# A change to a kernel

A Trainium2 kernel in raw Bass. Each change is traced through the code before it is run; then its result is given, and at the end why.

## The inputs

From the reference program:

~~~python
D_MODEL = 1024
BATCH = 1
SEQ = 512
DEPTH = 1
RET_HEADS = 4
RET_QK_DIM = 128
RET_V_DIM = 256
MLSTM_HEADS = 4
MLSTM_QK_DIM = 128
MLSTM_V_DIM = 256
CONV_WIDTH = 4
CHUNK = 128
ROPE_BASE = 10000.0
N_GROUPS = 4
EXPERTS_PER_GROUP = 8
N_EXPERTS = N_GROUPS * EXPERTS_PER_GROUP
TOP_K = 2
D_EXPERT = 512
MOE_BLOCK = 128
NORM_EPS = 1e-6
RET_QK = RET_HEADS * RET_QK_DIM
RET_V = RET_HEADS * RET_V_DIM
M_QK = MLSTM_HEADS * MLSTM_QK_DIM
M_V = MLSTM_HEADS * MLSTM_V_DIM
IN_SPLITS = (RET_QK, RET_QK, RET_V, RET_V, M_QK, M_QK, M_V, M_V, MLSTM_HEADS, MLSTM_HEADS, D_MODEL, D_MODEL)
D_IN = RET_QK * 2 + RET_V * 2 + M_QK * 2 + M_V * 2 + MLSTM_HEADS * 2 + D_MODEL * 2
kernel_name = "hybrid_retention_mlstm_hmoe"
_drawn_inputs = setup_inputs
def setup_inputs(seed: int = 0) -> dict:
    key = jax.random.key(seed)
    ks = jax.random.split(key, 24)
    L, D = DEPTH, D_MODEL
    def nrm(k, shape, scale):
        return jax.random.normal(k, shape, jnp.float32) * scale
    return {
        "x": nrm(ks[0], (BATCH, SEQ, D), 1.0),
        "norm_mix_w": 1.0 + nrm(ks[1], (L, D), 0.02),
        "w_in": nrm(ks[2], (L, D, D_IN), D ** -0.5),
        "ret_gn_w": 1.0 + nrm(ks[3], (L, RET_V), 0.02),
        "w_ret_branch": nrm(ks[4], (L, RET_V, D), RET_V ** -0.5),
        "mlstm_conv_w": nrm(ks[5], (L, CONV_WIDTH, 1, 2 * M_QK), CONV_WIDTH ** -0.5),
        "mlstm_conv_b": nrm(ks[6], (L, 2 * M_QK), 0.01),
        "b_igate": nrm(ks[7], (L, MLSTM_HEADS), 0.1),
        "b_fgate": jnp.linspace(3.0, 6.0, MLSTM_HEADS, dtype=jnp.float32)[None, :] + nrm(ks[8], (L, MLSTM_HEADS), 0.1),
        "mlstm_gn_w": 1.0 + nrm(ks[9], (L, M_V), 0.02),
        "w_mlstm_branch": nrm(ks[10], (L, M_V, D), M_V ** -0.5),
        "w_out": nrm(ks[11], (L, D, D), D ** -0.5),
        "norm_ffn_w": 1.0 + nrm(ks[12], (L, D), 0.02),
        "w_group": nrm(ks[13], (L, D, N_GROUPS), D ** -0.5),
        "b_group": nrm(ks[14], (L, N_GROUPS), 0.01),
        "w_expert_router": nrm(ks[15], (L, D, N_EXPERTS), D ** -0.5),
        "b_expert_router": nrm(ks[16], (L, N_EXPERTS), 0.01),
        "w_gate": nrm(ks[17], (L, N_EXPERTS, D, D_EXPERT), D ** -0.5),
        "w_up": nrm(ks[18], (L, N_EXPERTS, D, D_EXPERT), D ** -0.5),
        "w_down": nrm(ks[19], (L, N_EXPERTS, D_EXPERT, D), D_EXPERT ** -0.5),
        "norm_final_w": 1.0 + nrm(ks[20], (D,), 0.02),
    }
def setup_inputs(seed=0):
    import zlib
    import numpy as np
    out = dict(_drawn_inputs(seed))
    spreads = {}
    factors = {'ret_gn_w': 16.858,
     'mlstm_conv_b': 4.263,
     'b_igate': 64.0,
     'mlstm_gn_w': 10.724,
     'b_group': 16.979,
     'b_expert_router': 14.912,
     'norm_final_w': 8.726,
     'norm_ffn_w': 5.019}
    for name, (base, spread) in spreads.items():
        noise = np.random.default_rng([zlib.crc32(name.encode()), seed]).standard_normal(out[name].shape)
        drawn = base * np.exp(spread * noise) if base else spread * noise
        out[name] = jnp.asarray(drawn.astype(out[name].dtype))
    for name, factor in factors.items():
        out[name] = (out[name] * factor).astype(out[name].dtype)
    return out
~~~

## The kernel

This version passes the check below. Parts that the changes do not touch are left out, as marked.

~~~python
import concourse.bass as bass
from concourse import mybir
from contextlib import ExitStack
F32 = mybir.dt.float32
F32R = mybir.dt.float32r
F16 = mybir.dt.float16
I32 = mybir.dt.int32
ALU = mybir.AluOpType
ACT = mybir.ActivationFunctionType
AX = mybir.AxisListType
P = 128
T = 512
D = 1024
TT = T // P
KD = D // P
H = 4
DK = 128
DV = 256
# ... lines 19 to 31 left out
B_RQ, B_RK, B_RV, B_MQ, B_MK, B_MV, B_RG, B_GR, B_GM, B_MO, B_WR, B_WM, B_WO = 0, 1, 2, 4, 5, 6, 8, 10, 12, 14, 16, 18, 20
# ... lines 33 to 67 left out
def hybrid_block(nc, x, norm_mix_w, w_in, ret_gn_w, w_ret, conv_w, conv_b, b_i, b_f, mlstm_gn_w, w_mlstm, w_out,
                 norm_ffn_w, w_group, b_group, w_router, b_router, w_gate, w_up, w_down, norm_final_w, consts, out):
    ctx = ExitStack()
    with ctx:
# ... lines 72 to 74 left out
        def sem(name):
            return ctx.enter_context(nc.semaphore(name))
# ... lines 77 to 83 left out
        rkn = at("rkn", 56, [P, TT, 512])
# ... lines 85 to 96 left out
        selh = at("selh", 92.25, [H, H * P])
        rsg = at("rsg", 80, [P, 4, 512])
        mrg = at("mrg", 80, [P, KD, T])
        raw_moe = [at(f"raw_moe{s}", k, [P, 4, 512]) for s, k in
                   enumerate([64, 72, 0, 8, 16, 24, 80, 88, 32, 40, 48, 56, 96, 104, 112, 120, 144.5, 152.5])]
# ... lines 102 to 107 left out
        h2T = at("h2T", 144.5, [P, KD, T])
        irow = at("irow", 160.5, [P, T])
# ... lines 110 to 114 left out
        grow = at("grow", 174.5, [H, 5, T])
        gbc = at("gbc", 184.5, [P, H, T])
        mqT = at("mqT", 168.5, [P, H, T])
        mkT = at("mkT", 176.5, [P, H, T])
        sgm = at("sgm", 168.5, [P, KD, T])
# ... lines 120 to 124 left out
        hot = at("hot", 182.5, [P, T], F32R)
# ... lines 126 to 135 left out
        def small(name, shape, dt=F32):
            n = 1
            for s in shape[1:]:
                n *= s
            t = at(name, Small.top, shape, dt)
            Small.top += -(-n * 4 // 32) * 32 / KB
            return t
        vrow = at("vrow", 188.5, [64, P])
        wgr = at("wgr", 189, [P, KD, 2 * H])
        vcol = small("vcol", [P, 64])
        bif = small("bif", [H, 2])
        stat = small("stat", [P, 4, 16])
        rret = small("rret", [P, 16])
# ... lines 149 to 154 stand in the diff
        over = Small.top - 2 * P * 4 / KB
        wk = small("wk", [P, 2, P])
        what = at("what", over, [P, 2, TT, NE], F16)
        lg = at("lg", over + 1, [P, TT, 36])
        iot = at("iot", 188.5, [P, CAP])
        at16 = at("at16", 188.75, [P, 2, TT, CAP], F16)
        slotw = small("slotw", [P, 2, TT])
        cnt = small("cnt", [1, 2], I32)
        tok_tab = small("tok_tab", [P, PAIRS], I32)
        slot_tab = small("slot_tab", [P, PAIRS, 3])
        now = small("now", [P, 3])
        nwc = small("nwc", [P, KD])
        pos = small("pos", [P, 2, TT])
        tok_now = small("tok_now", [P, 1], I32)
        onesq = small("onesq", [P, P])
        ones16 = at("ones16", Small.top, [P, P], F16)
        before16 = at("before16", Small.top + 0.25, [P, P], F16)
        hot16 = at("hot16", Small.top + 0.5, [P, TT * NE], F16)
        rsq = small("rsq", [P, DV])
        assert base + Small.top * KB <= nc.sbuf_usable_end, (base + Small.top * KB, nc.sbuf_usable_end)
# ... lines 175 to 180 stand in the diff
        raw_in = [sem(f"raw_in{s}") for s in range(MIX_RAW)]
        moe_in = [sem(f"moe_in{s}") for s in range(MOE_RAW)]
        wh_ok, wl_ok = sem("heads_ready"), sem("tails_ready")
        pair_used = sem("pairs_used")
        full = [sem(f"bank_full{i}") for i in range(4)]
        free = [sem(f"bank_free{i}") for i in range(4)]
        v_own, a_own, p_own = sem("vector_own"), sem("scalar_own"), sem("pool_own")
        sq_ok, var_ok, root_ok = sem("squares"), sem("variance"), sem("root")
        vT, vC, zero_ok = sem("vectors_turned"), sem("vector_columns"), sem("memsets")
        xs_ok = [sem("x_scaled_even"), sem("x_scaled_odd")]
        at_ok = sem("slots_ready")
        it_ok, wrt_ok = sem("slot_numbers_ready"), sem("router_weights_ready")
        hT_ps, hTh_ok, hTl_ok = sem("h_turned"), sem("h_heads"), sem("h_tails")
        gwh_ok, gwl_ok, g_ps, grow_a = sem("gate_w_heads"), sem("gate_w_tails"), sem("gates_in_psum"), sem("gate_rows_copied")
# ... lines 195 to 202 stand in the diff
        conv_a, conv_v, conv_s, mqk_ok, wq_ok = (sem(n) for n in (
            "conv_first_tap", "conv_taps", "conv_sigmoid", "mqk_ready", "weighted_q_ready"))
        m_s, m_st, m_wk, m_o, m_rc, m_C, m_h = (sem(n) for n in (
            "ml_scores", "ml_weighted", "ml_keys", "ml_products", "ml_denominator", "ml_state", "ml_out"))
        rg_s, ret_ok, mo_v, hm_ok = sem("rgate_sigmoid"), sem("ret_gated"), sem("ml_gated"), sem("ml_normed")
        tr_ps, tr_h, tr_l = sem("out_turned"), sem("out_heads"), sem("out_tails")
        mg_ok, mgh_ok, mgl_ok = sem("merged"), sem("merged_heads"), sem("merged_tails")
        h2T_ps, h2T_v, h2T_a = (sem(n) for n in ("stream_turned", "turned_by_vector", "turned_by_scalar"))
        lg_ps, e1_in, e1_ok, e2_in, e2_ok, hot_in, pos_ps, hot_ok, tab_ps, tab_ok, cnt_ok = (sem(n) for n in (
            "logits", "group_exponents", "group_exps", "expert_exponents", "expert_exps", "routed", "positions",
            "one_hot_ready", "table_in_psum", "table_ready", "counts_ready"))
        gat, ww_ok, wt_ps, wt_ok, tok_c, now_ok = (sem(n) for n in (
            "gathered", "weights_by_expert", "weights_in_psum", "weight_table_ready", "token_column", "pair_columns"))
        xT_ps, xT_ok, first_used = sem("pair_x_turned"), sem("pair_x_copied"), sem("first_chunks_used")
        g_f, u_f, y_f = sem("gate_full"), sem("up_full"), [sem("y_full_left"), sem("y_full_right")]
        sg_ok, q_ok, h_ok, ht_ps, hf_ok = (sem(n) for n in ("gate_sigmoid", "silu_ready", "inner_ready", "inner_turned", "inner_copied"))
        yh_ok, yl_ok, oh_ok, c_ps, c_add = (sem(n) for n in ("y_heads", "y_tails", "token_hot", "combined", "combined_added"))
        fc_ps, fadd, fin_ok, out_in = (sem(n) for n in ("last_combined", "last_added", "out_ready", "out_stored"))
        pe_past, pool_past, sp_past = sem("tensor_past_waits"), sem("pool_past_waits"), sem("sync_past_waits")
# ... lines 222 to 241 left out
        def _(sp):
            for t in range(TT):
                sp.dma_start(xt[:, t, :], x[0][t * P:(t + 1) * P, :]).then_inc(x_in[t], 16)
            sp.dma_start(kc[:, :], consts[:, 0:K_SELH]).then_inc(c_in, 16)
            sp.dma_start(selh[:, :], consts[0:H, K_SELH:K_END]).then_inc(c_in, 16)
# ... lines 247 to 268 left out
            for n in range(MIX_RAW, 2 * BLOCKS):
                if n == 2 * B_WM + 2:
# ... lines 271 to 277 left out
                    sp.dma_start(brt[:, 0:NG], b_group[0:1, :].to_broadcast([P, NG])).then_inc(br_in, 16)
                    sp.dma_start(brt[:, NG:36], b_router[0:1, :].to_broadcast([P, NE])).then_inc(br_in, 16)
# ... lines 280 to 329 left out
            sp.dma_start(wfin, norm_final_w.rearrange("(a d) -> a d", a=1).to_broadcast([P, D])).then_inc(wf_in, 16)
# ... lines 331 to 335 left out
            most = sp.value_load(cnt[0:1, 0:1], min_val=0, max_val=T)
# ... lines 337 to 347 left out
        def _(pe):
            def turn(o, i, k=P):
                return nc.tensor.transpose(o, i, kc[0:k, K_IDENT:K_IDENT + k])
            pe.wait_ge(c_in, 32)
            pe.wait_ge(v_in, 80)
            turn(cb[:, 3, 0:64], vrow[:, :], 64).then_inc(vT, 1)
            for t in range(TT):
# ... lines 355 to 357 left out
                for k in range(KD):
                    m = turn((pj, cb)[k // 4][:, k % 4, t * P:(t + 1) * P], xs0[:, t, k * P:(k + 1) * P])
                    if t == TT - 1:
                        m.then_inc(hT_ps, 1)
            def mix_half(b, j, half, ah, al):
                s = j % RING
# ... lines 364 to 370 stand in the diff
                    cols = slice(i * P, (i + 1) * P)
                    for kk in range(2):
                        k = 2 * j + kk
# ... lines 374 to 377 left out
                        for n, (lhsT, rhs) in enumerate(ops):
# ... lines 379 to 381 left out
                    elif i == 3:
                        m.then_inc(pair_used, 1)
            def ret_scores(c, h):
                i, cs = 4 * c + h, slice(c * P, (c + 1) * P)
# ... lines 386 to 392 stand in the diff
            def ret_products(c, h):
                i, cs, hv = 4 * c + h, slice(c * P, (c + 1) * P), slice(h * DV, (h + 1) * DV)
                pe.wait_ge(r_st, i + 1)
                m = nc.tensor.matmul(cb[:, i % 2, P:P + DV], st[:, i % 2, :], rvo[:, c, hv], start=True, stop=c == 0)
                if c > 0:
                    pe.wait_ge(r_R, i - 3)
                    m = nc.tensor.matmul(cb[:, i % 2, P:P + DV], rqT[:, h, cs], Rst[:, h, :], start=False, stop=True)
                if c < TT - 1:
                    if i >= 2:
                        pe.wait_ge(r_R, i - 1)
                    m = nc.tensor.matmul(cb[:, 2 + i % 2, 0:DV], rkn[:, c, h * P:(h + 1) * P], rvo[:, c, hv], start=True, stop=True)
                m.then_inc(r_o, 1)
            def ml_scores(c, h):
                i, cs = 4 * c + h, slice(c * P, (c + 1) * P)
# ... lines 407 to 410 left out
                elif i >= 2:
                    pe.wait_ge(m_h, i - 1)
                    pe.wait_ge(m_C, min(i - 1, 12))
                nc.tensor.matmul(cb[:, i % 2, 0:P], mkT[:, h, cs], mqT[:, h, cs], start=True, stop=True)
                turn(cb[:, 2 + i % 2, 0:P], mkT[:, h, cs]).then_inc(m_s, 1)
            def ml_products(c, h):
                i, cs = 4 * c + h, slice(c * P, (c + 1) * P)
                pe.wait_ge(m_st, i + 1)
                m = nc.tensor.matmul(cb[:, i % 2, P:P + DA], st[:, i % 2, :], mva[:, c, h, :], start=True, stop=c == 0)
                if c > 0:
                    pe.wait_ge(m_C, i - 3)
                    pe.wait_ge(wq_ok, H)
                    m = nc.tensor.matmul(cb[:, i % 2, P:P + DA], gbc[:, h, cs], Cst[:, h, :], start=False, stop=True)
# ... lines 424 to 427 left out
            def turn_out(n, src):
# ... lines 429 to 431 left out
                elif n >= 4:
                    pe.wait_ge(tr_l, n - 3)
                if n in (8, 12):
                    pe.wait_ge(hm_ok, (n - 4) // 4)
# ... lines 436 to 441 stand in the diff
                    pe.wait_ge(gwl_ok, 2)
                    for k in range(KD):
# ... lines 444 to 460 stand in the diff
                    pe.wait_ge(tr_l, 2 * KD)
                for j in range(4):
                    if b == B_WO:
# ... lines 464 to 467 left out
                    if B_RG <= b < B_GM:
                        ml_scores(b - B_RG, j)
                    if b in (B_GM, B_GM + 1):
# ... lines 471 to 476 stand in the diff
                        if j == 3:
                            pe.wait_ge(grow_a, 2)
# ... lines 479 to 495 stand in the diff
                        ml_products(b - B_RG, j)
            def turn_stream(t):
                pe.wait_ge(free[t], BLOCKS)
                for half in range(2):
                    bank = cb[:, 2 * t + half, :] if t < 2 else pj[:, 2 * t + half - TT, :]
                    for k in range(4):
                        m = turn(bank[:, k * P:(k + 1) * P], x2[:, t, 512 * half + k:512 * (half + 1):4])
# ... lines 503 to 524 left out
            def turn_x(N, part):
# ... lines 526 to 528 left out
                for k in range(4):
                    m = turn(cb[:, part, k * P:(k + 1) * P], xg[:, 512 * part + k:512 * (part + 1):4])
# ... lines 531 to 583 left out
            def last_pair(r):
                n = PAIRS - 1
                N = r * PAIRS + n
# ... lines 587 to 596 left out
            def moe_round(r):
# ... lines 598 to 628 left out
                def pair(i, n):
                    N = N0 + i * LOOP_PAIRS + n
# ... lines 631 to 650 left out
            most = pe.value_load(cnt[0:1, 0:1], min_val=0, max_val=T)
# ... lines 652 to 656 left out
            N = extra * PAIRS + (PAIRS - 1)
# ... lines 658 to 667 left out
        def _(act):
            chain = [0]
            def own(ins):
                chain[0] += 1
                ins.then_inc(a_own, 1)
                act.wait_ge(a_own, chain[0])
            def mix_head(q):
                n = q // 2
                act.wait_ge(raw_in[n % MIX_RAW], 16 * (n // MIX_RAW + 1))
                if q >= RING:
                    wait_mix_pair(act, q - RING)
                nc.scalar.activation(wh[:, q % RING, :, :], raw_mix[n % MIX_RAW][:, 2 * (q % 2):2 * (q % 2) + 2, :], ACT.Copy).then_inc(wh_ok, 1)
# ... lines 680 to 685 stand in the diff
            root(0, TT)
            act.wait_ge(v_own, RSTD_STEPS)
            for t in (1, 3):
                nc.scalar.activation(xs0[:, t, :], xt[:, t, :], ACT.Copy, scale=stat[:, 2, t:t + 1]).then_inc(xs_ok[1], 1)
# ... lines 690 to 698 left out
            act.wait_ge(zero_ok, 3)
            for a in range(2):
                nc.scalar.activation(wgh[:, :, 32 * a:32 * a + H], wgr[:, :, H * a:H * a + H], ACT.Copy).then_inc(gwh_ok, 1)
            def bank_copy(b, i, dst):
                act.wait_ge(full[i], b + 1)
                nc.scalar.activation(dst, pj[:, i, :], ACT.Copy).then_inc(free[i], 1)
            def ret_output(i):
# ... lines 706 to 710 left out
                nc.scalar.activation(rvo[:, c, h * DV:(h + 1) * DV], cb[:, i % 2, P:P + DV], ACT.Copy).then_inc(r_out, 1)
            def ml_output(i):
                c, h = divmod(i, 4)
                act.wait_ge(m_rc, i + 1)
                nc.scalar.activation(mva[:, c, h, 0:DV], cb[:, i % 2, P:P + DV], ACT.Copy, scale=rden[:, i % 2:i % 2 + 1]).then_inc(m_h, 1)
# ... lines 716 to 720 left out
            for b in range(BLOCKS + 1):
                p = b - 1
                for i in range(4):
                    if p == B_RQ:
                        bank_copy(p, i, rqn[:, i, :])
                    if p == B_RK:
                        bank_copy(p, i, rkn[:, i, :])
                    if p in (B_RV, B_RV + 1):
                        bank_copy(p, i, rvo[:, i, 512 * (p - B_RV):512 * (p - B_RV + 1)])
                    if p in (B_MQ, B_MK):
                        if p == B_MQ and i == 0:
                            act.wait_ge(zero_ok, 3)
# ... lines 733 to 735 left out
                    if p in (B_MV, B_MV + 1):
                        h0 = 2 * (p - B_MV)
                        act.wait_ge(full[i], p + 1)
                        nc.scalar.activation(mva[:, i, h0:h0 + 2, 0:DV], pj[:, i, :].rearrange("p (h v) -> p h v", h=2), ACT.Copy).then_inc(free[i], 1)
# ... lines 740 to 759 left out
                    if p in (B_WM, B_WM + 1):
# ... lines 761 to 764 left out
                        nc.scalar.activation(mrgTh[:, ct, :], mrg[:, ct, :], ACT.Copy).then_inc(mgh_ok, 1)
                if b == BLOCKS:
                    break
                if b == B_RV:
                    act.wait_ge(g_ps, 1)
                    nc.scalar.activation(grow[:, 0, :], cb[0:H, 3, :], ACT.Identity, bias=bif[:, 0:1]).then_inc(grow_a, 1)
                    nc.scalar.activation(grow[:, 1, :], cb[32:32 + H, 3, :], ACT.Copy).then_inc(grow_a, 1)
                    act.wait_ge(f_abs, 1)
                    own(nc.scalar.activation(grow[:, 2, :], grow[:, 2, :], ACT.Exp, scale=-1.0))
                    nc.scalar.activation(grow[:, 2, :], grow[:, 2, :], ACT.Ln, bias=1.0).then_inc(f_log, 1)
                if b == B_MQ:
                    act.wait_ge(gex_in, 1)
                    nc.scalar.activation(gex[:, :, :], gex[:, :, :], ACT.Exp).then_inc(gex_ok, 1)
# ... lines 778 to 780 left out
                for j in range(4):
# ... lines 782 to 787 left out
                        ml_output(i - 1)
                    if q + LEAD < MIX_PAIRS:
                        mix_head(q + LEAD)
# ... lines 791 to 799 stand in the diff
                        for c in range(TT):
                            m = nc.scalar.activation(gbc[:, j, c * P:(c + 1) * P], gbc[:, j, c * P:(c + 1) * P], ACT.Exp, scale=-1.0,
                                                     bias=gcol[:, 3, 4 * j + c:4 * j + c + 1])
                        m.then_inc(wint_ok, 1)
                    if b in (B_MQ + 1, B_MK + 1):
# ... lines 805 to 807 left out
                        nc.scalar.activation(dst[:, j, :], convx[:, j, 3:3 + T], ACT.Identity, scale=vcol[:, 56 + n:57 + n], bias=vcol[:, 24 + n:25 + n]).then_inc(conv_a, 1)
# ... lines 809 to 812 left out
                    if B_RG <= b < B_GM:
# ... lines 814 to 817 left out
                        nc.scalar.activation(wk[:, i % 2, :], cb[:, 2 + i % 2, 0:P], ACT.Copy, scale=gex[:, 1, i:i + 1]).then_inc(m_wk, 1)
# ... lines 819 to 838 left out
            def stream_copy(t):
                act.wait_ge(h2T_ps, 2 * t + 2)
                bank = cb[:, 2 * t + 1, :] if t < 2 else pj[:, 2 * t + 1 - TT, :]
                nc.scalar.activation(h2T[:, 4:8, t * P:(t + 1) * P], bank.rearrange("p (k n) -> p k n", k=4), ACT.Copy).then_inc(h2T_a, 1)
# ... lines 843 to 857 left out
            def pair(N, last=False, first=False):
# ... lines 859 to 864 left out
                nc.scalar.activation(hf[:, :, :].rearrange("p f n -> p (f n)"), cb[:, 1, :], ACT.Copy).then_inc(hf_ok, 1)
                if not first:
                    act.wait_ge(c_ps, N * 8)
                for c in range(2):
                    act.wait_ge(y_f[c], N * 2 + 2)
                    nc.scalar.activation(yh[:, c * 512:(c + 1) * 512], pj[:, 2 + c, :], ACT.Copy, scale=now[:, 1:2]).then_inc(yh_ok, 1)
# ... lines 871 to 894 left out
        def _(dve):
            chain = [0]
            def own(ins):
                chain[0] += 1
                ins.then_inc(v_own, 1)
                dve.wait_ge(v_own, chain[0])
            V = nc.vector
            def mix_tail(q):
                dve.wait_ge(wh_ok, q + 1)
                n = q // 2
                V.tensor_tensor(wl[:, q % RING, :, :], raw_mix[n % MIX_RAW][:, 2 * (q % 2):2 * (q % 2) + 2, :],
                                wh[:, q % RING, :, :].bitcast(F32), ALU.subtract).then_inc(wl_ok, 1)
            def rstd(n, squares, width, dim, c=0):
                v, s, y, z = (stat[:, a, c:c + width] for a in range(4))
                V.tensor_scalar(v, squares, 1.0 / dim, EPS, ALU.mult, ALU.add).then_inc(var_ok, 1)
# ... lines 910 to 926 left out
            for k in range(KD):
                dve.wait_ge(hTh_ok, k + 1)
                V.scalar_tensor_tensor(hTl[:, k, :], (pj, cb)[k // 4][:, k % 4, :], vcol[:, k:k + 1], hTh[:, k, :].bitcast(F32), ALU.mult, ALU.subtract).then_inc(hTl_ok, 1)
                if k == 5:
                    mix_tail(2)
            for a in range(2):
                dve.wait_ge(gwh_ok, a + 1)
                V.tensor_tensor(wgl[:, :, 32 * a:32 * a + H], wgr[:, :, H * a:H * a + H], wgh[:, :, 32 * a:32 * a + H].bitcast(F32), ALU.subtract).then_inc(gwl_ok, 1)
            def rq_turned(t):
                dve.wait_ge(rqT_ps, t + 1)
                V.tensor_tensor(rqT[:, :, t * P:(t + 1) * P], cb[:, t, :].rearrange("p (h l) -> p h l", h=H),
                                kc[:, K_QDEC:K_QDEC + H * P].rearrange("p (h l) -> p h l", h=H), ALU.mult).then_inc(rqT_ok, 1)
# ... lines 939 to 941 left out
            def ret_state(i):
# ... lines 943 to 948 left out
                else:
                    V.scalar_tensor_tensor(Rst[:, h, :], Rst[:, h, :], GAMMA[h] ** P, cb[:, 2 + i % 2, 0:DV], ALU.mult, ALU.add).then_inc(r_R, 1)
# ... lines 951 to 954 left out
            def ml_state(i):
# ... lines 956 to 960 left out
                own(V.tensor_scalar(tmp, den, -1.0, gex[:, 0, i:i + 1], ALU.mult, ALU.max))
# ... lines 962 to 965 left out
                elif c < TT - 1:
                    V.scalar_tensor_tensor(Cst[:, h, :], Cst[:, h, :], gex[:, 2, i:i + 1], cb[:, 2 + i % 2, P:P + DA], ALU.mult, ALU.add).then_inc(m_C, 1)
            def merged_tail(ct):
                dve.wait_ge(mgh_ok, ct + 1)
                V.tensor_tensor(mrgTl[:, ct, :], mrg[:, ct, :], mrgTh[:, ct, :].bitcast(F32), ALU.subtract).then_inc(mgl_ok, 1)
            def out_tail(n):
# ... lines 972 to 977 stand in the diff
                    if p in (B_RG, B_RG + 1):
                        n = 4 * (p - B_RG) + i
                        dve.wait_ge(rg_s, n + 1)
# ... lines 981 to 994 left out
                    if p in (B_WO, B_WO + 1):
                        half = slice(512 * (p - B_WO), 512 * (p - B_WO + 1))
# ... lines 997 to 999 left out
                        V.tensor_tensor(x2[:, i, half], pj[:, i, :], x2[:, i, half], ALU.add).then_inc(free[i], 1)
                if p in (B_WM, B_WM + 1):
                    for i in range(4):
                        ct = 4 * (p - B_WM) + i
                        dve.wait_ge(free[i], p + 1)
                        V.tensor_tensor(mrg[:, ct, :], mrg[:, ct, :], sgm[:, ct, :], ALU.add).then_inc(mg_ok, 1)
# ... lines 1006 to 1010 left out
                if b == B_WO + 1:
                    dve.wait_ge(br_in, 128)
                    V.tensor_tensor(wrt[:, :, :], wrt[:, :, :], nwc[:, :].unsqueeze(2).to_broadcast([P, KD, 36]), ALU.mult).then_inc(wrt_ok, 1)
                if b == B_RV:
# ... lines 1015 to 1043 stand in the diff
                    own(V.tensor_copy(rret[:, :], stat[:, 2, :]))
                    dve.wait_ge(gex_ok, 1)
                for j in range(4):
                    q = 4 * b + j
                    i = 4 * (b - B_MQ) + j
                    if 0 < i < 16:
                        ret_state(i - 1)
# ... lines 1051 to 1063 stand in the diff
                        m.then_inc(dt_in, 1)
                    if B_MQ <= b < B_RG:
                        ret_masked(4 * (b - B_MQ) + j)
                    if b in (B_MQ + 1, B_MK + 1):
# ... lines 1068 to 1070 left out
                        for tap in range(3):
                            m = V.scalar_tensor_tensor(dst, convx[:, j, tap:tap + T], vcol[:, 32 + 8 * tap + n:33 + 8 * tap + n], dst, ALU.mult, ALU.add)
# ... lines 1073 to 1077 left out
                    if b == B_MV + 1:
                        if j == 0:
                            dve.wait_ge(mqk_ok, 8)
                        dve.wait_ge(wint_ok, j + 1)
                        V.tensor_tensor(gbc[:, j, :], gbc[:, j, :], mqT[:, j, :], ALU.mult).then_inc(wq_ok, 1)
                    if B_RG <= b < B_GM:
                        if b == B_RG and j == 0:
                            dve.wait_ge(dt_ok, H)
# ... lines 1086 to 1090 left out
                    if p in (B_RG, B_RG + 1):
                        dve.wait_ge(free[j], p + 1)
                        for a in range(2):
                            h = 2 * (p - B_RG) + a
                            V.scalar_tensor_tensor(rvo[:, j, h * DV:(h + 1) * DV], rvo[:, j, h * DV:(h + 1) * DV], rret[:, 4 * j + h:4 * j + h + 1],
# ... lines 1096 to 1105 left out
                if b == B_RV:
                    rq_turned(3)
# ... lines 1108 to 1131 left out
            V.tensor_tensor(tiles(5, NG), gl, gmax.unsqueeze(2).to_broadcast([P, TT, NG]), ALU.subtract).then_inc(e1_in, 1)
# ... lines 1133 to 1141 left out
            V.tensor_tensor(rt[:, 6, 0:TT], m2, m1, ALU.subtract).then_inc(e2_in, 1)
            first_best(el, m2, NE, 2, 4)
            V.tensor_tensor(hot16[:, :], rt[:, 1, :], rt[:, 2, :], ALU.add).then_inc(hot_in, 1)
# ... lines 1145 to 1171 left out
            def add(N, groups):
                for g in groups:
# ... lines 1174 to 1176 left out
                    V.tensor_tensor(part, part, cb[:, 2 + g % 2, :], ALU.add).then_inc(c_add, 1)
# ... lines 1178 to 1182 left out
            def pair(N, first=False, last=False, bare=False):
# ... lines 1184 to 1202 left out
                for c in range(2):
                    dve.wait_ge(yh_ok, N * 2 + (c + 1))
                    V.scalar_tensor_tensor(yl[:, c * 512:(c + 1) * 512], pj[:, 2 + c, :], now[:, 1:2], yh[:, c * 512:(c + 1) * 512].bitcast(F32),
                                           ALU.mult, ALU.subtract).then_inc(yl_ok, 1)
            def moe_round(r):
                N0 = r * PAIRS
                if not isinstance(r, int):
# ... lines 1210 to 1212 left out
                    V.tensor_scalar(iot[:, :], iot[:, :], float(CAP), None, ALU.add).then_inc(it_ok, 1)
# ... lines 1214 to 1223 left out
                V.tensor_scalar(tok_tab[:, :], cb[:, 2, 0:PAIRS], float(NO_TOKEN), None, ALU.add).then_inc(tab_ok, 1)
# ... lines 1225 to 1244 left out
            pair(extra * PAIRS + (PAIRS - 1), last=True)
            dve.wait_ge(wf_in, 16)
            for g in range(8):
# ... lines 1248 to 1250 left out
                V.tensor_tensor(part, part, (cb[:, 2, :], cb[:, 3, :], pj[:, 0, :], pj[:, 1, :])[g % 4], ALU.add).then_inc(fadd, 1)
# ... lines 1252 to 1257 left out
        def _(pool):
            pool.memset(onesq[:, :], 1.0).then_inc(zero_ok, 1)
            pool.wait_ge(hTl_ok, KD)
            pool.memset(wgh[:, :, :].bitcast(F32), 0.0).then_inc(zero_ok, 1)
            pool.memset(convx[:, :, 0:3], 0.0)
            pool.memset(mva[:, :, :, DV:DA], 1.0)
            pool.memset(wgl[:, :, :].bitcast(F32), 0.0).then_inc(zero_ok, 1)
            chain = [0]
            def own(ins):
                chain[0] += 1
                ins.then_inc(p_own, 1)
                pool.wait_ge(p_own, chain[0])
            def rotate(t, src, done):
                if done:
                    pool.wait_ge(rope_ok, done)
                xx = src[:, t, :].rearrange("p (h a d) -> p h a d", h=H, a=2)
                cos = kc[:, K_COS + 64 * t:K_COS + 64 * (t + 1)].unsqueeze(1)
                sin = kc[:, K_SIN + 64 * t:K_SIN + 64 * (t + 1)].unsqueeze(1).to_broadcast([P, H, 64])
                a_ = rtmp[:, 0, :].rearrange("p (h a d) -> p h a d", h=H, a=2)
                b_ = rtmp[:, 1, :].rearrange("p (h a d) -> p h a d", h=H, a=2)
                nc.gpsimd.tensor_tensor(rtmp[:, 0, :].rearrange("p (g d) -> p g d", d=64), src[:, t, :].rearrange("p (g d) -> p g d", d=64),
                                cos.to_broadcast([P, 2 * H, 64]), ALU.mult)
                nc.gpsimd.tensor_tensor(b_[:, :, 0, :], xx[:, :, 1, :], sin, ALU.mult)
                own(nc.gpsimd.tensor_tensor(b_[:, :, 1, :], xx[:, :, 0, :], sin, ALU.mult))
                nc.gpsimd.tensor_tensor(xx[:, :, 0, :], a_[:, :, 0, :], b_[:, :, 0, :], ALU.subtract)
                last = nc.gpsimd.tensor_tensor(xx[:, :, 1, :], a_[:, :, 1, :], b_[:, :, 1, :], ALU.add)
                return last
            pool.wait_ge(c_in, 32)
            for t in range(TT):
                pool.wait_ge(free[t], B_RQ + 1)
                rotate(t, rqn, t).then_inc(rope_ok, 1)
            for t in range(TT):
                pool.wait_ge(free[t], B_RK + 1)
# ... lines 1291 to 1296 stand in the diff
            pool.wait_ge(zero_ok, 4)
            def gather(N, n, copies=0):
                if not isinstance(N, int) or N > 0:
# ... lines 1300 to 1308 left out
                pool.indirect_dma_start(xg[:, :], None, x_dram, bass.IndirectOffsetOnAxis(ap=column, axis=0),
                                        bounds_check=T - 1, oob_is_err=False).then_inc(gat, 16)
            def columns(N, n):
# ... lines 1312 to 1314 left out
                col = slice(n, n + 1) if isinstance(n, int) else bass.ds(n, 1)
                pool.tensor_copy(now[:, :].unsqueeze(1), slot_tab[:, col, :]).then_inc(now_ok, 1)
# ... lines 1317 to 1330 left out
            most = pool.value_load(cnt[0:1, 0:1], min_val=0, max_val=T)
# ... lines 1332 to 1381 left out
~~~

## The check

Each version is built for the chip and then run in the instruction-level simulator with its race detector on. The run must end, and the outputs must be finite and agree with the reference within bounds. A version can fail by a data race, a semaphore race, a deadlock, NaN or inf, wrong values, a read of memory that it has not written, or a refusal by the build. The simulator fills memory that was never written with NaN and refuses most reads of bytes that still belong to an earlier tile.

## Change 1, to the kernel above

~~~diff
--- before.py
+++ after.py
@@ -149,6 +149,7 @@
         ssq = small("ssq", [P, 16])
         mprev = small("mprev", [H, TT + 1])
         gcol = small("gcol", [P, 5, 16])
+        gmix = small("gmix", [H, 2, H, TT])
         gex = small("gex", [P, 3, 16])
         rden = small("rden", [P, 2])
         st = small("st", [P, 2, P])
@@ -175,6 +176,7 @@
         pj = ctx.enter_context(nc.psum_tensor("pj", [P, 4, 512], F32))
         cb = ctx.enter_context(nc.psum_tensor("cb", [P, 4, 512], F32))
         x_dram = nc.dram_tensor("x_scratch", [T, D], F32).ap()
+        g_dram = nc.dram_tensor("g_scratch", [1, H, T], F32).ap()
         c_in, v_in, wg_in, br_in, xr_in, ir_in, wf_in, st_in = (sem(n) for n in (
             "consts_in", "vectors_in", "gate_w_in", "router_in", "x_again_in", "token_row_in", "final_row_in", "stream_in_dram"))
         x_in = [sem(f"x_in{t}") for t in range(TT)]
@@ -195,8 +197,8 @@
         f_abs, f_log, grow_ok, gtiny, gcol_ok = (sem(n) for n in (
             "forget_abs", "forget_log", "gate_rows_ready", "gate_columns_in_psum", "gate_columns_ready"))
         gex_in, gex_ok = sem("gate_exponents"), sem("gate_exps")
-        gb_ps, gb_ok, dt_in, dt_ok, wint_ok = (sem(n) for n in (
-            "G_broadcast", "G_copied", "decay_exponents", "decay_ready", "inter_weight_ready"))
+        gd_out, gb_in, gmix_ok, dt_in, dt_ok, wint_ok = (sem(n) for n in (
+            "G_in_dram", "G_broadcast_in", "G_by_head", "decay_exponents", "decay_ready", "inter_weight_ready"))
         rope_ok, rqT_ps, rqT_ok, rkT_ps, rkT_ok = (sem(n) for n in (
             "rotated", "rq_turned", "rqT_ready", "rk_turned", "rkT_ready"))
         r_s, r_st, r_o, r_out, r_R = (sem(n) for n in ("ret_scores", "ret_masked", "ret_products", "ret_out", "ret_state"))
@@ -364,7 +366,7 @@
                 if half == 0:
                     pe.wait_ge(wl_ok, 4 * b + j + 1)
                     if b == 0:
-                        pe.wait_ge(hTl_ok, max(2 * j + 2, 4))
+                        pe.wait_ge(hTl_ok, 2 * j + 2)
                 for i in (2 * half, 2 * half + 1):
                     if j == 0 and b > 0:
                         pe.wait_ge(free[i], b)
@@ -386,7 +388,6 @@
                 if i == 0:
                     pe.wait_ge(rqT_ok, TT)
                     pe.wait_ge(rkT_ok, TT)
-                    pe.wait_ge(gb_ok, H)
                 elif i >= 2:
                     pe.wait_ge(r_out, i - 1)
                 nc.tensor.matmul(cb[:, i % 2, 0:P], rkT[:, h, cs], rqT[:, h, cs], start=True, stop=True).then_inc(r_s, 1)
@@ -436,6 +437,16 @@
                 for t in range(TT):
                     m = turn(cb[:, n % 4, t * P:(t + 1) * P], src(t, n % KD))
                 m.then_inc(tr_ps, 1)
+            def gate_columns(a):
+                if a == 0:
+                    pe.wait_ge(grow_ok, 1)
+                    pe.wait_ge(rqT_ok, TT)
+                for c in range(TT):
+                    turn(cb[:, 3, a * 16 + c * 4:a * 16 + c * 4 + 4], grow[:, (3, 2, 4)[a], c * P:(c + 1) * P], H)
+                if a == 2:
+                    pe.wait_ge(gmix_ok, 1)
+                    nc.tensor.matmul(cb[:, 3, 48:80], onesq[0:H, :], gmix[:, :, :, :].rearrange("k a h c -> k (a h c)"),
+                                     start=True, stop=True).then_inc(gtiny, 1)
             for b in range(BLOCKS):
                 act = (hTh, hTl) if b < B_WR else (retTh, retTl) if b < B_WM else (mixTh, mixTl) if b < B_WO else (mrgTh, mrgTl)
                 if b == B_RK:
@@ -444,17 +455,6 @@
                         for n, (w_, a_) in enumerate(((wgh, hTh), (wgh, hTl), (wgl, hTh))):
                             m = nc.tensor.matmul(cb[:, 3, :], w_[:, k, :], a_[:, k, :], start=k == 0 and n == 0, stop=k == KD - 1 and n == 2)
                     m.then_inc(g_ps, 1)
-                if b == B_RV + 1:
-                    pe.wait_ge(grow_ok, 1)
-                    pe.wait_ge(rqT_ok, TT)
-                    for a in range(3):
-                        for c in range(TT):
-                            turn(cb[:, 3, a * 16 + c * 4:a * 16 + c * 4 + 4], grow[:, (3, 2, 4)[a], c * P:(c + 1) * P], H)
-                    for h in range(H):
-                        sel = selh[:, h * P:(h + 1) * P]
-                        nc.tensor.matmul(cb[:, 3, 48 + 4 * h:52 + 4 * h], sel, mprev[:, 0:TT], start=True, stop=True)
-                        m = nc.tensor.matmul(cb[:, 3, 64 + 4 * h:68 + 4 * h], sel, grow[:, 4, P - 1:T:P], start=True, stop=True)
-                    m.then_inc(gtiny, 1)
                 if b == B_WR:
                     pe.wait_ge(tr_l, KD)
                 if b == B_WM:
@@ -471,6 +471,17 @@
                         turn_out(4 * (b - B_GM) + j, lambda t, n: rvo[:, t, n * P:(n + 1) * P])
                     if b in (B_WR, B_WR + 1):
                         turn_out(8 + 4 * (b - B_WR) + j, lambda t, n: mva[:, t, n // 2, (n % 2) * P:(n % 2 + 1) * P])
+                    if b == B_RV + 1:
+                        pe.wait_ge(rope_ok, TT + j + 1)
+                        if j == 0:
+                            pe.wait_ge(rqT_ok, 1)
+                        if j == 3:
+                            pe.wait_ge(gcol_ok, 1)
+                        for h in range(H):
+                            m = turn(cb[:, j, h * P:(h + 1) * P], rkn[:, j, h * P:(h + 1) * P])
+                        m.then_inc(rkT_ps, 1)
+                        if j in (1, 2):
+                            gate_columns(2 * j - 2)
                     mix_half(b, j, 1, *act)
                     if b == B_RV:
                         pe.wait_ge(rope_ok, j + 1)
@@ -479,17 +490,8 @@
                         for h in range(H):
                             m = turn(cb[:, j, h * P:(h + 1) * P], rqn[:, j, h * P:(h + 1) * P])
                         m.then_inc(rqT_ps, 1)
-                    if b == B_RV + 1:
-                        pe.wait_ge(rope_ok, TT + j + 1)
-                        if j == 3:
-                            pe.wait_ge(gcol_ok, 1)
-                        for h in range(H):
-                            m = turn(cb[:, j, h * P:(h + 1) * P], rkn[:, j, h * P:(h + 1) * P])
-                        m.then_inc(rkT_ps, 1)
-                        for h in ((), (0,), (1,), (2, 3))[j]:
-                            pe.wait_ge(rkT_ok, h + 1)
-                            nc.tensor.matmul(cb[:, h, :], selh[:, h * P:(h + 1) * P], grow[:, 4, :],
-                                             start=True, stop=True).then_inc(gb_ps, 1)
+                    if b == B_RV + 1 and j == 1:
+                        gate_columns(1)
                     if B_MQ <= b < B_RG:
                         ret_products(b - B_MQ, j)
                     if B_RG <= b < B_GM:
@@ -680,6 +682,8 @@
             def root(n, width, c=0):
                 act.wait_ge(var_ok, n + 1)
                 nc.scalar.activation(stat[:, 1, c:c + width], stat[:, 0, c:c + width], ACT.Sqrt).then_inc(root_ok, 1)
+            act.wait_ge(zero_ok, 1)
+            nc.scalar.activation(rret[:, 0:1], onesq[:, 0:1], ACT.Sqrt)
             for t in range(TT):
                 act.wait_ge(x_in[t], 16)
                 nc.scalar.activation(rvo[:, t, :], xt[:, t, :], ACT.Square, accum_out=ssq[:, t:t + 1]).then_inc(sq_ok, 1)
@@ -791,9 +795,6 @@
                     if b == B_RV + 1:
                         act.wait_ge(rkT_ps, j + 1)
                         nc.scalar.activation(rkT[:, :, j * P:(j + 1) * P], cb[:, j, :].rearrange("p (h l) -> p h l", h=H), ACT.Copy).then_inc(rkT_ok, 1)
-                        for h in ((), (0,), (1,), (2, 3))[j]:
-                            act.wait_ge(gb_ps, h + 1)
-                            nc.scalar.activation(gbc[:, h, :], cb[:, h, :], ACT.Copy).then_inc(gb_ok, 1)
                     if b == B_MQ:
                         act.wait_ge(dt_in, j + 1)
                         nc.scalar.activation(dT[:, j, :], dT[:, j, :], ACT.Exp, scale=-1.0).then_inc(dt_ok, 1)
@@ -972,6 +973,33 @@
                 dve.wait_ge(tr_h, n + 1)
                 V.scalar_tensor_tensor((retTl, mixTl)[n // KD][:, n % KD, :], cb[:, n % 4, :], vcol[:, 8 + n:9 + n],
                                        (retTh, mixTh)[n // KD][:, n % KD, :].bitcast(F32), ALU.mult, ALU.subtract).then_inc(tr_l, 1)
+            def forget_sums():
+                dve.wait_ge(f_log, 1)
+                own(V.scalar_tensor_tensor(grow[:, 1, :], grow[:, 1, :], 0.0, grow[:, 2, :], ALU.min, ALU.subtract))
+                for c in range(TT):
+                    cs = slice(c * P, (c + 1) * P)
+                    m = V.tensor_tensor_scan(grow[:, 2, cs], onesq[0:H, :], grow[:, 1, cs], 0.0, ALU.mult, ALU.add)
+                own(m)
+                own(V.tensor_tensor(grow[:, 3, :], grow[:, 0, :], grow[:, 2, :], ALU.subtract))
+                own(V.memset(mprev[:, 0:1], 0.0))
+            def running_max(c):
+                cs, end = slice(c * P, (c + 1) * P), (c + 1) * P - 1
+                own(V.tensor_tensor_scan(grow[:, 4, cs], grow[:, 3, cs], grow[:, 3, cs], mprev[:, c:c + 1], ALU.max, ALU.max))
+                own(V.tensor_tensor(mprev[:, c + 1:c + 2], grow[:, 2, end:end + 1], grow[:, 4, end:end + 1], ALU.add))
+            def by_head():
+                mask = selh[:, 0:H * P:P].unsqueeze(2).to_broadcast([H, H, TT])
+                for a, v in enumerate((mprev[:, 0:TT], grow[:, 4, P - 1:T:P])):
+                    m = V.tensor_tensor(gmix[:, a, :, :], v.unsqueeze(1).to_broadcast([H, H, TT]), mask, ALU.mult)
+                m.then_inc(gmix_ok, 1)
+            def gate_exponents():
+                dve.wait_ge(gtiny, 1)
+                V.tensor_copy(gcol[:, :, :], cb[:, 3, 0:80].rearrange("p (a n) -> p a n", a=5)).then_inc(gcol_ok, 1)
+                dve.wait_ge(gcol_ok, 1)
+                last = gcol[:, 4, :].rearrange("p (h c) -> p c h", h=H)
+                V.scalar_tensor_tensor(gex[:, 0, :], gcol[:, 1, :], -1.0, gcol[:, 2, :], ALU.mult, ALU.subtract)
+                V.tensor_tensor(gex[:, 1, :].rearrange("p (c h) -> p c h", h=H), gcol[:, 0, :].rearrange("p (c h) -> p c h", h=H), last, ALU.subtract)
+                V.tensor_tensor(gex[:, 2, :].rearrange("p (c h) -> p c h", h=H), gcol[:, 3, :].rearrange("p (h c) -> p c h", h=H), last, ALU.subtract).then_inc(gex_in, 1)
+            dve.wait_ge(c_in, 32)
             for b in range(BLOCKS + 1):
                 p = b - 1
                 for i in range(4):
@@ -1015,29 +1043,6 @@
                     dve.wait_ge(grow_a, 2)
                     own(V.tensor_scalar(grow[:, 1, :], grow[:, 1, :], bif[:, 1:2], None, ALU.add))
                     V.scalar_tensor_tensor(grow[:, 2, :], grow[:, 1, :], -1.0, grow[:, 1, :], ALU.mult, ALU.max).then_inc(f_abs, 1)
-                    dve.wait_ge(f_log, 1)
-                    own(V.scalar_tensor_tensor(grow[:, 1, :], grow[:, 1, :], 0.0, grow[:, 2, :], ALU.min, ALU.subtract))
-                    for c in range(TT):
-                        cs = slice(c * P, (c + 1) * P)
-                        m = V.tensor_tensor_scan(grow[:, 2, cs], onesq[0:H, :], grow[:, 1, cs], 0.0, ALU.mult, ALU.add)
-                    own(m)
-                    own(V.tensor_tensor(grow[:, 3, :], grow[:, 0, :], grow[:, 2, :], ALU.subtract))
-                    own(V.memset(mprev[:, 0:1], 0.0))
-                    for c in range(TT):
-                        cs, end = slice(c * P, (c + 1) * P), (c + 1) * P - 1
-                        own(V.tensor_tensor_scan(grow[:, 4, cs], grow[:, 3, cs], grow[:, 3, cs], mprev[:, c:c + 1], ALU.max, ALU.max))
-                        m = V.tensor_tensor(mprev[:, c + 1:c + 2], grow[:, 2, end:end + 1], grow[:, 4, end:end + 1], ALU.add)
-                        if c < TT - 1:
-                            own(m)
-                    m.then_inc(grow_ok, 1)
-                if b == B_RV + 1:
-                    dve.wait_ge(gtiny, 1)
-                    V.tensor_copy(gcol[:, :, :], cb[:, 3, 0:80].rearrange("p (a n) -> p a n", a=5)).then_inc(gcol_ok, 1)
-                    dve.wait_ge(gcol_ok, 1)
-                    last = gcol[:, 4, :].rearrange("p (h c) -> p c h", h=H)
-                    V.scalar_tensor_tensor(gex[:, 0, :], gcol[:, 1, :], -1.0, gcol[:, 2, :], ALU.mult, ALU.subtract)
-                    V.tensor_tensor(gex[:, 1, :].rearrange("p (c h) -> p c h", h=H), gcol[:, 0, :].rearrange("p (c h) -> p c h", h=H), last, ALU.subtract)
-                    V.tensor_tensor(gex[:, 2, :].rearrange("p (c h) -> p c h", h=H), gcol[:, 3, :].rearrange("p (h c) -> p c h", h=H), last, ALU.subtract).then_inc(gex_in, 1)
                 if b == B_RG:
                     dve.wait_ge(r_out, 16)
                     rstd(1, ssq[:, :], 16, DV)
@@ -1051,13 +1056,25 @@
                     i = 4 * (b - B_RG) + j
                     if 0 < i < 17:
                         ml_state(i - 1)
+                    if b == B_RV + 1 and j == 3:
+                        gate_exponents()
                     if q + LEAD < MIX_PAIRS:
                         mix_tail(q + LEAD)
                     if b == B_RV:
-                        if j >= 1:
+                        if j == 0:
+                            forget_sums()
+                        if j in (1, 2):
+                            running_max(2 * j - 2)
                             rq_turned(j - 1)
+                            running_max(2 * j - 1)
+                        if j == 2:
+                            V.engine_nop().then_inc(grow_ok, 1)
+                            by_head()
+                        if j == 3:
+                            rq_turned(2)
                     if b == B_MQ:
-                        dve.wait_ge(gb_ok, j + 1)
+                        if j == 0:
+                            dve.wait_ge(gb_in, 16)
                         for c in range(TT):
                             m = V.scalar_tensor_tensor(dT[:, j, c * P:(c + 1) * P], gbc[:, j, c * P:(c + 1) * P], gcol[:, 0, 4 * c + j:4 * c + j + 1],
                                                        kc[:, K_NOTYET:K_NOTYET + P], ALU.subtract, ALU.add)
@@ -1291,6 +1308,10 @@
                 own(rotate(t, rkn, TT + t))
                 kk = rkn[:, t, :].rearrange("p (h d) -> p h d", h=H)
                 nc.gpsimd.tensor_tensor(kk, kk, kc[:, K_KDEC:K_KDEC + H].unsqueeze(2).to_broadcast([P, H, DK]), ALU.mult).then_inc(rope_ok, 1)
+            pool.wait_ge(grow_ok, 1)
+            pool.dma_start(g_dram[0], grow[:, 4, :]).then_inc(gd_out, 16)
+            pool.wait_ge(gd_out, 16)
+            pool.dma_start(gbc[:, :, :], g_dram.to_broadcast([P, H, T])).then_inc(gb_in, 16)
             pool.wait_ge(lg_ps, 1)
             pool.memset(xg[:, :], 0.0).then_inc(zero_ok, 1)
             pool.wait_ge(st_in, 16 * TT)
~~~

### Trace

1. The diff, in order.
- `gmix` [H,2,H,TT] is added, 128 bytes per partition.
- `g_dram` [1,H,T] is added.
- `gb_ps`/`gb_ok` go; `gd_out`, `gb_in`, `gmix_ok` come.
- `mix_half`: the b == 0 wait on `hTl_ok` falls from `max(2 * j + 2, 4)` to `2 * j + 2`. It touches the pj banks and hTh/hTl.
- `ret_scores` loses `gb_ok`.
- The tensor gate work becomes `gate_columns(a)` on cb bank 3, placed inside block 5 (`B_RV + 1`). `gtiny` moves with it.
- Turns of rkn into cb[:, j] move ahead of `mix_half(b, j, 1)`, and the G broadcast matmuls go.
- Scalar: an early Sqrt from onesq into rret[:, 0:1], and the G copies go.
- Vector: the gate chain is cut into pieces over blocks 4 and 5, `grow_ok` comes from an `engine_nop`, and `gb_in` replaces `gb_ok`.
- Pool: grow row 4 goes to DRAM and back into gbc.

2. `hTl_ok` wait. Could pj be overwritten while it still holds turned h? The prologue writes `(pj, cb)[k // 4][:, k % 4, ...]`, so k = 0..3 sit in pj banks 0..3. The vector loop reads `(pj, cb)[k // 4][:, k % 4, :]` and increments `hTl_ok` once per k. A value of 2 shows only that k = 0 and 1, banks 0 and 1, were read.
- b=0, j=0, half 0: waits `wl_ok` >= 1 and `hTl_ok` >= 2, then works on i = 0 and 1. These banks are released.
- b=0, j=0, half 1: `if half == 0` is false, so neither wait is met. `if j == 0 and b > 0` is false, so `free` is not waited on. The loop takes i = 2 and 3 and accumulates into pj[:, 2] and pj[:, 3].
- The vector's `scalar_tensor_tensor` for k = 2 and k = 3 reads those two banks, and values 3 and 4 of `hTl_ok` report it.

3. Does another edge close step 2? `wl_ok` >= 1 comes from `mix_tail(0)`. Its place is in lines left out or ahead of the k loop; `mix_tail(2)` sits at k == 5, and tails come in order. Even if `mix_tail(0)` ran inside the loop, j = 0 would gain nothing unless it followed k = 3. The removed floor of 4 was exactly the release of banks 2 and 3. Lines 374 to 377 are left out and sit inside the kk loop, beside the choice of `ops`; nothing printed there waits for the tails. The calls at 464 to 467 are also unseen, but half 1 at j=0 precedes the j=1 call, where `hTl_ok` >= 4 would first be demanded. On the printed lines the tensor write and the vector read are unordered. The Trainium skill's PSUM page also says a TensorE write and a VectorE read in one bank and quadrant at once collide, and that the hardware does not arbitrate.

4. The moved rkn turns. Is cb[:, j] released by `rq_turned`? j=0 waits `rqT_ok` >= 1. j=1 waits only `rope_ok` >= 6 before writing cb[:, 1]; `gate_columns(0)` with `rqT_ok` >= TT comes after that turn. The other wait is `wl_ok` >= 22, that is `mix_tail(21)`. The prologue performs `mix_tail(2)`, so LEAD is at least 3 and `mix_tail(21)` runs at q = 18 or sooner. At q = 18 (b=4, j=2) the order is mix_tail, `running_max(2)`, `rq_turned(1)`. So 22 does not cover `rq_turned(1)`, which reads cb[:, 1]. `free[i]` >= 5 comes from scalar copies, and rope_ok from Pool waiting on `free[t]` >= 2; neither printed chain passes through `rq_turned(1)`. This is a second unordered pair. j=2 and j=3 follow `rqT_ok` >= 4.

5. `gate_columns` values. Columns 0..47 hold the three groups of 16; the matmul fills 48:80, 32 columns, from onesq[0:H] (K=4, M=128) and gmix flattened a,h,c. The mask `selh[:, 0:H * P:P]` takes one element per head, so if selh is the head selector its old use implies, summing over k gives v[h,c], the same layout as before. `start=True` clears bits, not the transposed data. Bank 3 is then read after `gtiny`, and the j=3 turn waits for `gcol_ok`. This is correct.

6. Vector gate chain. `forget_sums` waits `f_log`; Scalar issues the Ln before its j loop and needs only `f_abs`, which is issued earlier by Vector, so there is no cycle. `running_max(0)` and `(1)` run at j=1, `(2)` and `(3)` at j=2, each with `own`. The nop is an engine instruction behind completed results. `by_head` reads mprev[:, 0:4] and grow row 4 after those waits, and `gmix_ok` precedes the matmul.
`gate_exponents` at q = 23 waits `gtiny`, which the tensor queue issues at j=2 needing `wl_ok` 23, already reached. No deadlock arises here.

7. Pool path. The DMA reads grow row 4 after `grow_ok`, waits `gd_out` 16, which the DMA page requires for a DMA reading another's data, then broadcasts into gbc. gbc starts at 184.5 and spans 8 KiB, over vrow and wgr. Vector's `grow_ok` follows its wgr reads and its `gwh_ok` waits, covering Scalar's wgr reads. The dT work waits `gb_in` 16 once for all heads. Scalar's Exp over gbc sits behind the decay work. This closes.

8. Early Sqrt: onesq is written by Pool under `zero_ok` 1, the first of its increments, and `act.wait_ge(zero_ok, 1)` covers it. The rret value is overwritten later from stat, by Vector, after Scalar's long chain. Nothing here comes before step 2.

9. Weighing. The earliest fault is the b=0, j=0, half=1 write to pj banks 2 and 3 with only two tails known read; it stands on every schedule as an unordered pair. The cb[:, 1] pair in block 5 is of the same kind and comes later. Wrong values could follow if timing overlapped, but the race detector should report first. The forecast is a data race in PSUM.

Verdict before the run: it fails with a data race (chance of passing: 6 in 100).

### Result

The version failed with a data race.

~~~text
PsumBankConflict: PSUM bank conflict (core 0): PE WRITE(pj) and the earlier Activation READ(pj) both use PSUM bank 2, partitions 0-31, and nothing orders them: the earlier instruction is Activation instruction #13 and engine PE is only synchronized with Activation instructions through #12.
Prior Instruction I-6578 : ACT Activation wait:S[h_turned]>=3 out=[dt.float32r@hTh_49_set+1024:[[4096, 128], [1, 512]]] in=[dt.float32@pj_set+1024:[[2048, 128], [1, 512]], 0, dt.float32@vcol_124_set+2:[[64, 128], [1, 1]], 0] func=ActivationFunctionType.Identity  update:S[h_heads]++1
Current Instruction I-1489 :  PE Matmult out=[dt.float32@pj_set+1024:[[2048, 128], [1, 512]]] in=[dt.float32r@wh_90_set:[[4096, 128], [1, 512]], dt.float32r@hTh_49_set+256:[[4096, 128], [1, 128]]] start_tensor_calc=True stop_tensor_calc=False tile_size=(128, 128) tile_position=(0, 0) 
~~~

## Trying a fix

Step 2: I-1489, a PE Matmult, starts pj bank 2 (`+1024`) in half 1, while PE knows Activation only through #12. Unordered I-6578, #13, precedes `hTl_ok` 3. Half 1 needs 4; half 0 keeps 2. Step 4's `cb[:, 1]` turn likewise needs `rqT_ok` 2.

~~~diff
--- before.py
+++ after.py
@@ -368,4 +368,6 @@
                     if b == 0:
                         pe.wait_ge(hTl_ok, 2 * j + 2)
+                elif b == 0 and j == 0:
+                    pe.wait_ge(hTl_ok, 4)
                 for i in (2 * half, 2 * half + 1):
                     if j == 0 and b > 0:
@@ -474,6 +476,6 @@
                     if b == B_RV + 1:
                         pe.wait_ge(rope_ok, TT + j + 1)
-                        if j == 0:
-                            pe.wait_ge(rqT_ok, 1)
+                        if j < 2:
+                            pe.wait_ge(rqT_ok, j + 1)
                         if j == 3:
                             pe.wait_ge(gcol_ok, 1)
~~~

`hTl_ok` 4 follows the tails of k = 2 and 3, each behind its `hTh_ok`, so both readers of banks 2 and 3 are covered. `rqT_ok` 2 covers `rq_turned(1)`, which precedes the DVE's wait for `gtiny`, so neither wait should close a cycle. No space is added. The remaining risk is a hidden fault in the DMA into `gbc`, whose range overlaps earlier tiles and whose other neighbours are partly in left-out lines. Chance of passing: 85 in 100.

The patched version passed the check.

The pass confirms the `hTl_ok` 4 wait for `pj` banks 2 and 3; the patched version was not run on a chip. That hunk cures the fault and keeps the change, giving up only half 1's early start. Restoring `max(2 * j + 2, 4)` would also mend it, but would hold back half 0. The `rqT_ok` hunk closes the pair of step 4 on the printed lines, but no run tested it alone.

## Why change 1 failed

The rule is the PSUM page's: two engines may not touch one bank and quadrant unordered. Before the change, the floor of 4 in `max(2 * j + 2, 4)` protected both halves.

A chip could be harmed, if the timing lets the accesses overlap or the write come first: overlap gives a collision error and wrong read data, and a matmul that lands first destroys turned h not yet read.

The trace in hindsight. The forecast was right, and step 2 decided it. It paired the write with Vector's read; the message names Scalar's, released by the same missing wait. Steps 1, 4, 6 and 9 misnumber the blocks: the printed constants give `B_RV` = 2, so the pieces stand in blocks 2 and 3, not 4 and 5. Step 4's `wl_ok` 22, q = 18 and `free[i]` 5 should be 14, 10 and 3, and step 6's q = 23 and `wl_ok` 23 should be 15 and 15; the orderings argued from them stay the same. Step 3 rested partly on left-out lines for `mix_tail(0)` and the `ops` choice; the message settles that no hidden wait orders the pair.

Step 4's second fault, the j = 1 turn into `cb[:, 1]` against `rq_turned(1)`, was never reported by a run, because the first race ended the failing one. Recounted, the wait at b = 3, j = 1 is `wl_ok` 14, which is `mix_tail(13)`, issued by q = 10 (b = 2, j = 2) at the latest, ahead of `rq_turned(1)`, so the doubt stands on the printed lines. The patched version does not have it: `pe.wait_ge(rqT_ok, j + 1)` waits for 2 there.

To carry over. When a wait count that guards PSUM reuse is lowered, list the banks each following write touches, including a later half with no wait of its own, and check that the new count covers every engine's reads of them.
